# A change to a kernel

A Trainium2 kernel in Tile. Each change is traced through the code before it is run; then its result is given, and at the end why.

## The inputs

From the reference program:

~~~python
D_MODEL = 2048
BATCH = 1
SEQ = 256
DEPTH = 2
HEAD_DIM = 128
ROT_DIM = HEAD_DIM // 4
ROPE_THETA = 500000.0
NORM_EPS = 1e-6
D_FF = 4 * D_MODEL
D_PLE = 256
N_A_LAYERS = DEPTH // 2
N_B_LAYERS = DEPTH - N_A_LAYERS
QBLOCK = 128
NEG_INF = -1e30
FORCE_SCORE = 1e9
TINY = 1e-20
DILATED_GROUPS = ((128, 1), (512, 4), (2048, 16))
HEADS_PER_GROUP_A = D_MODEL // (2 * HEAD_DIM)
NSA_HEADS = D_MODEL // HEAD_DIM
NSA_KV_GROUPS = 4
CMP_LEN = 32
CMP_STRIDE = 16
CMP_HIDDEN = 2 * HEAD_DIM
SLC_LEN = 64
SLC_TOP_N = 16
WIN_LEN = 512
N_NSA_BRANCH = 3
kernel_name = "yoco_dilated_nsa_hybrid"
_drawn_inputs = setup_inputs
def setup_inputs(seed: int = 0) -> dict:
    key = jax.random.key(seed)
    ks = jax.random.split(key, 24)
    f32 = jnp.float32
    def nrm(k, shape, fan_in, scale=1.0):
        return jax.random.normal(k, shape, f32) * (scale * fan_in ** -0.5)
    def gain(k, shape):
        return 1.0 + 0.02 * jax.random.normal(k, shape, f32)
    GA = len(DILATED_GROUPS)
    a_in_cols = 3 * GA * HEADS_PER_GROUP_A * HEAD_DIM
    a_out_rows = HEADS_PER_GROUP_A * HEAD_DIM
    b_q_cols = NSA_HEADS * HEAD_DIM + N_NSA_BRANCH * NSA_HEADS
    kv_cols = 6 * NSA_KV_GROUPS * HEAD_DIM
    return {
        "x": jax.random.normal(ks[0], (BATCH, SEQ, D_MODEL), f32),
        "p": jax.random.normal(ks[1], (DEPTH, BATCH, SEQ, D_PLE), f32),
        "a_w_in": nrm(ks[2], (N_A_LAYERS, D_MODEL, a_in_cols), D_MODEL),
        "a_w_out": nrm(ks[3], (N_A_LAYERS, a_out_rows, D_MODEL), a_out_rows),
        "b_w_qg": nrm(ks[4], (N_B_LAYERS, D_MODEL, b_q_cols), D_MODEL),
        "b_w_out": nrm(ks[5], (N_B_LAYERS, NSA_HEADS * HEAD_DIM, D_MODEL), NSA_HEADS * HEAD_DIM),
        "kv_norm_g": gain(ks[6], (D_MODEL,)),
        "w_kv_shared": nrm(ks[7], (D_MODEL, kv_cols), D_MODEL),
        "cmp_pe_k": 0.1 * jax.random.normal(ks[8], (CMP_LEN, HEAD_DIM), f32),
        "cmp_w1_k": nrm(ks[9], (CMP_LEN * HEAD_DIM, CMP_HIDDEN), CMP_LEN * HEAD_DIM),
        "cmp_w2_k": nrm(ks[10], (CMP_HIDDEN, HEAD_DIM), CMP_HIDDEN, 2.0),
        "cmp_pe_v": 0.1 * jax.random.normal(ks[11], (CMP_LEN, HEAD_DIM), f32),
        "cmp_w1_v": nrm(ks[12], (CMP_LEN * HEAD_DIM, CMP_HIDDEN), CMP_LEN * HEAD_DIM),
        "cmp_w2_v": nrm(ks[13], (CMP_HIDDEN, HEAD_DIM), CMP_HIDDEN, 2.0),
        "attn_norm_g": gain(ks[14], (DEPTH, D_MODEL)),
        "mlp_norm_g": gain(ks[15], (DEPTH, D_MODEL)),
        "mlp_w1": nrm(ks[16], (DEPTH, D_MODEL, D_FF), D_MODEL),
        "mlp_w2": nrm(ks[17], (DEPTH, D_FF, D_MODEL), D_FF, 0.5),
        "ple_norm_g": gain(ks[18], (DEPTH, D_MODEL)),
        "ple_w_gate": nrm(ks[19], (DEPTH, D_MODEL, D_MODEL), D_MODEL),
        "ple_w_proj": nrm(ks[20], (DEPTH, D_PLE, D_MODEL), D_PLE, 0.5),
        "final_norm_g": gain(ks[21], (D_MODEL,)),
    }
def setup_inputs(seed=0):
    import zlib
    import numpy as np
    out = dict(_drawn_inputs(seed))
    spreads = {}
    factors = {'kv_norm_g': 6.148,
     'cmp_pe_k': 4.098,
     'attn_norm_g': 6.448,
     'mlp_norm_g': 3.634,
     'ple_norm_g': 64.0,
     'final_norm_g': 7.596,
     'cmp_pe_v': 8.0}
    for name, (base, spread) in spreads.items():
        noise = np.random.default_rng([zlib.crc32(name.encode()), seed]).standard_normal(out[name].shape)
        drawn = base * np.exp(spread * noise) if base else spread * noise
        out[name] = __import__('jax').numpy.asarray(drawn.astype(out[name].dtype))
    for name, factor in factors.items():
        out[name] = (out[name] * factor).astype(out[name].dtype)
    return out
~~~

## The kernel

This version passes the check below. Parts that the changes do not touch are left out, as marked.

~~~python
import math
from contextlib import ExitStack
import numpy as np
import concourse.bass as bass
import concourse.tile as tile
from concourse import mybir
from concourse._compat import with_exitstack
F32 = mybir.dt.float32
F32R = mybir.dt.float32r
AF = mybir.ActivationFunctionType
ALU = mybir.AluOpType
P = 128
D = 2048
T = 256
KT = D // P
DH = 128
EPS = 1e-6
SCALE = DH ** -0.5
NEG = -1e30
TINY = 1e-20
HA = 8
NGA = 3
HB = 16
GB = 4
NFB = 4
CH = 1024
ROPE_SWAP = [(j + 16) % 32 for j in range(32)]
DMA_AHEAD = 7
SPLIT_AHEAD = 3
RAW_BUFS, HI_BUFS, LO_BUFS = 4, 6, 5
G_ATTN, G_MLP, G_PLE, G_KV, G_FIN = 0, 2, 4, 6, 7
def f32(ap):
    return ap.bitcast(F32)
class Program:
    def __init__(self):
        self.steps, self.active, self.waiting, self.after = [], [], [], []
    def op(self, fn):
        self.steps.append((None, fn))
    def chunk(self, src, fn):
        self.steps.append((src, fn))
    def collect(self, fn):
        kept, self.steps = self.steps, []
        fn()
        got, self.steps = self.steps, kept
        return got
    def advance(self):
        started, self.waiting = self.waiting, []
        going = []
        for g in self.active + started:
            try:
                (self.after if next(g) == "tensor" else going).append(g)
            except StopIteration:
                pass
        self.active = going
    def finish_tensor(self):
        after, self.after = self.after, []
        for g in after:
            self.begin(g)
    def until(self, cond):
        for _ in range(100):
            if cond():
                return
            self.advance()
            self.finish_tensor()
        raise RuntimeError("a step waits for what no earlier step makes")
    def begin(self, g):
        try:
            next(g)
            self.active.append(g)
        except StopIteration:
            pass
    def run(self, load, copy, sub):
        srcs = [s for s, _ in self.steps if s is not None]
        raw, hi, lo = {}, {}, {}
        loaded = at = copied = subbed = 0
        for src, fn in self.steps:
            if src is None:
                g = fn()
                if g is not None:
                    self.begin(g)
                continue
            starting = at < KT // 2
            if starting:
                self.advance()
            ahead = max(0, min(SPLIT_AHEAD, at - KT // 2 + 2))
            while loaded < len(srcs) and loaded <= at + DMA_AHEAD:
                if loaded >= RAW_BUFS and loaded - RAW_BUFS >= subbed:
                    break
                raw[loaded] = load(loaded, srcs[loaded])
                loaded += 1
            while copied < loaded and copied <= at + ahead + (ahead > 0):
                hi[copied] = copy(raw[copied])
                copied += 1
            while subbed < copied and subbed <= at + ahead:
                lo[subbed] = sub(raw.pop(subbed), hi[subbed])
                subbed += 1
            if not starting:
                self.advance()
            self.waiting += fn(hi.pop(at), lo.pop(at)) or []
            self.finish_tensor()
            at += 1
        self.until(lambda: not self.active and not self.waiting)
@with_exitstack
def kernel_body(ctx: ExitStack, tc: tile.TileContext, a: dict, out: bass.AP):
    nc = tc.nc
    ctx.enter_context(tc.manual_schedule())
    prog = Program()
    const = ctx.enter_context(tc.tile_pool(name="const", bufs=1))
    xpool = ctx.enter_context(tc.tile_pool(name="x", bufs=1))
    stat = ctx.enter_context(tc.tile_pool(name="stat", bufs=2))
    tmp = ctx.enter_context(tc.tile_pool(name="tmp", bufs=2))
    xap = ctx.enter_context(tc.tile_pool(name="xa", bufs=KT))
    wpool = ctx.enter_context(tc.tile_pool(name="w", bufs=4))
    pspool = ctx.enter_context(tc.tile_pool(name="ps", bufs=1, space=bass.MemoryType.PSUM))
    cur = {}
    def open_pool(key):
        es = ExitStack()
        cur[key] = es.enter_context(tc.tile_pool(name=key, reuse_waits="tile", bufs=1))
        cur[key + "/es"] = es
    def close_pool(key):
        cur.pop(key)
        cur.pop(key + "/es").close()
    def bank():
        return pspool.tile([P, 512], F32, tag="mm", name="mm", bufs=4)
    def banks2():
        return pspool.tile([P, 2, 512], F32, tag="at", name="at", bufs=2)
    gains = const.tile([P, 8, KT], F32, name="gains")
    nc.sync.dma_start(gains, a["gains"])
    xp = [xpool.tile([P, 2 * T], F32, name=f"x{j}") for j in range(KT // 2)]
    x = [xp[k // 2][:, k % 2 * T:(k % 2 + 1) * T] for k in range(KT)]
    ones = const.tile([P, P], F32, name="ones")
    nc.vector.memset(ones, 1.0)
    ident = const.tile([P, P], F32, name="ident")
    ropeC = const.tile([32, T], F32, name="ropeC")
    ropeS = const.tile([32, T], F32, name="ropeS")
    pair = const.tile([P, 64], F32, name="pair")
    warm = const.tile([P, 1], F32, name="warm")
    nc.scalar.copy(warm, ones[:, :1])
    def load_x(j):
        nc.sync.dma_start(xp[j], a["xT"][:, j * 2 * T:(j + 1) * 2 * T])
    def load(n, src):
        t = wpool.tile([P, CH], F32, tag="raw", name="raw", bufs=RAW_BUFS)
        nc.sync.dma_start(t, src)
        if n < KT // 2 - 1:
            load_x(n + 1)
        return t
    def copy(t):
        hi = wpool.tile([P, CH], F32R, tag="hi", name="whi", bufs=HI_BUFS)
        nc.scalar.copy(hi, t)
        return hi
    def sub(t, hi):
        lo = wpool.tile([P, CH], F32R, tag="lo", name="wlo", bufs=LO_BUFS)
        nc.vector.tensor_sub(lo, t, f32(hi))
        return lo
    class Norm:
        def __init__(self):
            self.acc, self.n, self.done, self.r = None, 0, 0, None
        def square(self, k, eng=None):
            s = stat.tile([P, T], F32, tag="acc", name="acc") if self.n == 0 else \
                tmp.tile([P, T], F32, tag="sq", name="sq", bufs=3)
            if self.n == 0:
                self.acc = s
            if eng is None:
                nc.scalar.activation(s, x[k], AF.Square)
            else:
                eng.tensor_mul(s, x[k], x[k])
            self.n += 1
            return s
        def add(self, s, eng=None):
            if s is not self.acc:
                (eng or nc.vector).tensor_add(self.acc, self.acc, s)
            self.done += 1
        def column(self, parts):
            ps = banks2()[:, 0, :] if parity[0] else bank()
            for j in range(2):
                for i, p in enumerate(parts):
                    nc.tensor.matmul(ps[:, j:j + 1], p[:, j * P:(j + 1) * P], ones[:, :1],
                                     start=i == 0, stop=i == len(parts) - 1)
            return ps
        def root(self, ps):
            self.v, self.z = (stat.tile([P, 2], F32, tag=n, name=n) for n in ("sv", "sz"))
            nc.vector.tensor_scalar(self.v, ps[:, :2], 1.0 / D, EPS, op0=ALU.mult, op1=ALU.add)
            nc.scalar.activation(self.z, self.v, AF.Sqrt)
        def invert(self):
            v, z = self.v, self.z
            y, r = (stat.tile([P, 2], F32, tag=n, name=n) for n in ("sy", "col"))
            nc.vector.reciprocal(y, z)
            nc.vector.tensor_mul(z, y, y)
            nc.vector.scalar_tensor_tensor(z, z, -0.5, v, op0=ALU.mult, op1=ALU.mult)
            nc.vector.scalar_tensor_tensor(r, z, 1.5, y, op0=ALU.add, op1=ALU.mult)
            self.diag = stat.tile([P, T], F32, tag="diag", name="diag", bufs=1)
            for j in range(2):
                nc.vector.tensor_scalar_mul(self.diag[:, j * P:(j + 1) * P], ident, r[:, j:j + 1])
            self.col = r
        def spread(self, ps):
            nc.tensor.matmul(ps[:, 128:128 + T], ones, self.diag, start=True, stop=True)
            return ps[:, 128:128 + T]
        def factor(self, roped=False):
            while self.done < KT:
                yield
            yield "tensor"
            ps = self.column([self.acc])
            yield
            self.root(ps)
            yield
            self.invert()
            yield "tensor"
            rp = self.spread(ps)
            yield
            r = stat.tile([P, T], F32, tag="sr", name="sr", bufs=1)
            nc.scalar.copy(r, rp)
            if roped:
                yield
                self.rc = stat.tile([P, T], F32, tag="rc", name="rc", bufs=1)
                self.rs = stat.tile([32, T], F32, tag="rs", name="rs", bufs=1)
                nc.vector.tensor_mul(self.rs, r[:32, :], ropeS)
                nc.vector.tensor_copy(self.rc, r)
                nc.vector.tensor_mul(self.rc[:32, :], r[:32, :], ropeC)
            self.r = r
        @property
        def rb(self):
            return self.r
    def split_hi(k, gi):
        t = xap.tile([P, 2 * T], F32R, tag="xa", name="xa")
        nc.scalar.activation(t[:, :T], x[k], AF.Identity, scale=gains[:, gi, k:k + 1])
        return t
    def split_lo(t, k, gi):
        nc.vector.scalar_tensor_tensor(t[:, T:], x[k], gains[:, gi, k:k + 1], f32(t[:, :T]),
                                       op0=ALU.mult, op1=ALU.subtract)
    def split_x(k, gi, to):
        t = split_hi(k, gi)
        yield
        split_lo(t, k, gi)
        to[k] = t
    def renorm(k, gi, to, norm):
        t = split_hi(k, gi)
        s = norm.square(k)
        yield
        split_lo(t, k, gi)
        to[k] = t
        norm.add(s)
    def have(acts, k):
        prog.until(lambda: acts[k] is not None)
        return acts[k]
    def mm_tile(ps, hi, lo, col, rhs, first, last):
        nc.tensor.matmul(ps, hi[:, col:col + P], rhs, start=first, stop=False)
        nc.tensor.matmul(ps[:, :T], lo[:, col:col + P], rhs[:, :T], start=False, stop=last)
    def sum_halves(ps):
        s = tmp.tile([P, T], F32, tag="es", name="es", bufs=4)
        nc.scalar.copy(s, ps[:, :T])
        t = tmp.tile([P, T], F32, tag="et", name="et", bufs=7)
        nc.vector.tensor_add(t, ps[:, T:], s)
        return t
    parity = [0]
    def four_banks():
        parity[0] ^= 1
        if parity[0]:
            return [bank() for _ in range(4)]
        return [p[:, i, :] for p in (banks2(), banks2()) for i in range(2)]
    def delayed(g, n):
        for _ in range(n):
            yield
        yield from g
    def quad(src, nk, acts, done, hooks=None, single_ring=False, late=False):
        st = []
        for c in range(nk // 2):
            def step(hi, lo, c=c):
                if c == 0:
                    st.extend([bank() for _ in range(4)] if single_ring else four_banks())
                for i in range(2):
                    have(acts, 2 * c + i)
                for f in range(4):
                    for i in range(2):
                        k = 2 * c + i
                        mm_tile(st[f], hi, lo, i * 512 + f * P, acts[k], k == 0, k == nk - 1)
                if c < nk // 2 - 1:
                    return []
                return [delayed(done(f, st[f]), f // 2 if late else 0) for f in range(4)]
            prog.chunk(src(c), step)
            for fn in (hooks or {}).get(c, ()):
                prog.op(fn)
    def single(src, acts, done, mid=(), ring=bank, one_half=False):
        st = []
        for c in range(2):
            def step(hi, lo, c=c):
                if c == 0:
                    st.append(ring())
                for i in range(8):
                    k = 8 * c + i
                    if one_half:
                        xg, ps = have(acts, k), st[0][:, :T]
                        wh, wl = hi[:, i * P:(i + 1) * P], lo[:, i * P:(i + 1) * P]
                        nc.tensor.matmul(ps, wh, xg[:, :T], start=k == 0, stop=False)
                        nc.tensor.matmul(ps, wh, xg[:, T:], start=False, stop=False)
                        nc.tensor.matmul(ps, wl, xg[:, :T], start=False, stop=k == KT - 1)
                        continue
                    mm_tile(st[0], hi, lo, i * P, have(acts, k), k == 0, k == KT - 1)
                return [done(st[0])] if c else []
            prog.chunk(src(c), step)
            if c == 0:
                for fn in mid:
                    prog.op(fn)
    def token_major(src, acts, done, hooks=None, ring=bank):
        st = []
        for c in range(KT // 2):
            def step(hi, lo, c=c):
                if c == 0:
                    if ring is bank:
                        st.extend([bank(), bank()])
                    else:
                        b = banks2()
                        st.extend([b[:, 0, :], b[:, 1, :]])
                for i in range(2):
                    k = 2 * c + i
                    xg = have(acts, k)
                    wh, wl = hi[:, i * 512:(i + 1) * 512], lo[:, i * 512:(i + 1) * 512]
                    for j in range(2):
                        xh, xl = xg[:, j * P:(j + 1) * P], xg[:, T + j * P:T + (j + 1) * P]
                        nc.tensor.matmul(st[j], xh, wh, start=k == 0, stop=False)
                        nc.tensor.matmul(st[j], xl, wh, start=False, stop=False)
                        nc.tensor.matmul(st[j], xh, wl, start=False, stop=k == KT - 1)
                return [done(j, st[j]) for j in range(2)] if c == KT // 2 - 1 else []
            prog.chunk(src(c), step)
            for fn in (hooks or {}).get(c, ()):
                prog.op(fn)
    def to_head(ps, norm, dst, roped, mark, late=0):
        t = sum_halves(ps)
        for _ in range(1 + late):
            yield
        while norm.r is None:
            yield
        if callable(dst):
# ... lines 333 to 335 left out
        else:
            sh = tmp.tile([32, T], F32, tag="rsh", name="rsh", bufs=2)
# ... lines 338 to 341 left out
        mark()
    def split_to(dst, src):
        nc.scalar.copy(dst[:, :T], src)
        yield
        nc.vector.tensor_sub(dst[:, T:], src, f32(dst[:, :T]))
    def add_to_x(k, ps):
        nc.vector.tensor_add(x[k], ps[:, :T], x[k])
        nc.vector.tensor_add(x[k], ps[:, T:], x[k])
    def new_x():
        return [None] * KT
    def out_proj(src, nk, oT, gi, to, norm, hooks, single_ring):
        for q in range(4):
            def done(f, ps, q=q):
                add_to_x(4 * q + f, ps)
                yield
                yield from renorm(4 * q + f, gi, to, norm)
            quad(lambda c, q=q: src[q * (nk // 2) + c], nk, oT, done, hooks if q == 0 else None,
                 single_ring and q == 0, True)
            if q == 0 and single_ring:
                prog.op(lambda: parity.__setitem__(0, 1))
    def mlp(layer, xg, norm, to, norm2):
        for b in range(NFB):
            h = [None] * 16
            for q in range(4):
                def done(f, ps, q=q, h=h):
                    t = sum_halves(ps)
                    yield
                    while norm.r is None:
                        yield
                    nc.vector.scalar_tensor_tensor(t, t, 0.0, norm.rb, op0=ALU.max, op1=ALU.mult)
                    yield
                    nc.scalar.activation(t, t, AF.Square)
                    ht = cur["h"].tile([P, 2 * T], F32R, tag="h", name="h", bufs=20)
                    yield from split_to(ht, t)
                    h[4 * q + f] = ht
                base = layer * 128 + (b * 4 + q) * 8
                quad(lambda c, base=base: a["w1"][base + c], KT, xg, done,
                     {4: [norm.factor]} if b == 0 and q == 0 else None, late=True)
            for q in range(4):
                def done(f, ps, q=q, b=b):
                    k = 4 * q + f
                    add_to_x(k, ps)
                    if b == NFB - 1:
                        yield
                        yield from renorm(k, G_PLE + layer, to, norm2)
                base = layer * 128 + (b * 4 + q) * 8
                quad(lambda c, base=base: a["w2"][base + c], 16, h, done, late=True)
    def load_p(layer, to):
        for k in range(2):
            s = cur["h"].tile([P, T], F32, tag="ps", name="ps", bufs=2)
            nc.gpsimd.dma_start(s, a["pT"][layer][:, k * T:(k + 1) * T])
            t = cur["h"].tile([P, 2 * T], F32R, tag="pg", name="pg", bufs=2)
            yield
            yield from split_to(t, s)
            to[k] = t
    def ple(layer, pg, xg, norm, nxt, norm2, last):
        pj = [None] * KT
        def last_gate(ps):
            k = KT - 1
            prog.until(lambda: norm2.done == k)
            t = tmp.tile([P, T], F32, tag="et", name="et", bufs=7)
            nc.vector.tensor_mul(t, ps[:, :T], norm.rb)
            nc.scalar.activation(t, t, AF.Sigmoid)
            nc.scalar.activation(warm, ones[:, :1], AF.Sqrt)
            nc.vector.tensor_mul(t, t, pj[k])
            nc.vector.tensor_add(x[k], x[k], t)
            s = norm2.square(k, nc.vector)
            col = norm2.column([norm2.acc, s])
            norm2.root(col)
            nc.scalar.activation(x[k], x[k], AF.Identity, scale=gains[:, G_FIN, k:k + 1])
            norm2.invert()
            r = norm2.spread(col)
            for j in range(KT // 2):
                x2 = xp[j].rearrange("p (n t) -> p n t", t=T)
                nc.vector.tensor_mul(x2, x2, r[:, None, :].to_broadcast([P, 2, T]))
                (nc.sync, nc.scalar)[j % 2].dma_start(out[:, 2 * j * T:(2 * j + 2) * T], xp[j])
            return
            yield
        def gate_done(k, ps):
            t = sum_halves(ps)
            for _ in range(k % 4 // 2):
                yield
            while norm.r is None:
                yield
            nc.vector.tensor_mul(t, t, norm.rb)
            yield
            nc.scalar.activation(t, t, AF.Sigmoid)
            yield
            nc.vector.tensor_mul(t, t, pj[k])
            nc.vector.tensor_add(x[k], x[k], t)
            yield
            if last or k < 12:
                s = norm2.square(k)
                if last:
                    nc.scalar.activation(x[k], x[k], AF.Identity, scale=gains[:, G_FIN, k:k + 1])
                yield
                norm2.add(s)
            else:
                yield from renorm(k, G_KV, nxt, norm2)
        for q in range(4):
            def proj_done(f, ps, q=q):
                s = tmp.tile([P, T], F32, tag="es", name="es", bufs=4)
                nc.scalar.copy(s, ps[:, :T])
                t = cur["h"].tile([P, T], F32, tag="pj", name="pj", bufs=8)
                nc.vector.tensor_add(t, ps[:, T:], s)
                pj[4 * q + f] = t
                return
                yield
            quad(lambda c, q=q: a["w_proj"][layer * 4 + q], 2, pg, proj_done)
            hooks = {4: [norm.factor]} if q == 0 else {}
            if q == 3 and not last:
                for c in range(6):
                    hooks[c] = [lambda k=k: split_x(k, G_KV, nxt) for k in (2 * c, 2 * c + 1)]
            if q == 3 and last:
                for f in range(4):
                    single(lambda c, f=f: a["w_gl"][2 * f + c], xg,
                           (lambda ps, k=12 + f: gate_done(k, ps)) if f < 3 else last_gate,
                           ring=lambda: banks2()[:, 0, :], one_half=f == 3)
            else:
                quad(lambda c, q=q: a["w_gate"][layer * 32 + q * 8 + c], KT, xg,
                     lambda f, ps, q=q: gate_done(4 * q + f, ps), hooks)
    n_a0, n_m0, n_p0, n_b1, n_m1, n_p1, n_fin = (Norm() for _ in range(7))
    x_a0, x_m0, x_p0, x_kv, x_a1, x_m1, x_p1 = (new_x() for _ in range(7))
    def start0():
        load_x(0)
        open_pool("A")
        pa = cur["A"]
        cur["mA0"] = pa.tile([P, NGA * P], F32, name="mA0")
        cur["mA1"] = pa.tile([P, NGA * T], F32, name="mA1")
    def tables():
        nc.gpsimd.dma_start(ident, a["ident"])
        nc.vector.tensor_add(pair, ident[:, :64], ident[:, 64:])
        nc.gpsimd.dma_start(ropeC, a["ropeC"])
        nc.gpsimd.dma_start(ropeS, a["ropeS"])
        nc.gpsimd.dma_start(cur["mA0"], a["mA0"])
        nc.gpsimd.dma_start(cur["mA1"], a["mA1"])
    prog.op(start0)
    def start_x(k):
        yield from split_x(k, G_ATTN, x_a0)
        s = n_a0.square(k, nc.gpsimd)
        n_a0.add(s, nc.gpsimd)
    prog.op(lambda: start_x(0))
    prog.op(lambda: start_x(1))
    qk, va, ready = {}, {}, {}
    oT = [None] * HA
    def qk_done(h, i, ps):
        if i == 0:
            qk[h] = cur["A"].tile([P, 6 * T], F32, tag="qk", name="qk", bufs=2)
            ready[h] = 0
        def mark():
            ready[h] += 1
        yield from to_head(ps, n_a0, qk[h][:, i * T:(i + 1) * T], True, mark)
    def v_done(u, j, ps):
        if j == 0:
            va[u] = cur["A"].tile([P, 2, 512], F32, tag="va", name="va", bufs=3)
        while n_a0.r is None:
            yield
        nc.scalar.activation(va[u][:, j, :], ps, AF.Identity, scale=n_a0.col[:, j:j + 1])
        ready["v", u, j] = True
    sm = {}
    def a_scores(h):
        prog.until(lambda: ready.get(h) == 6)
        sb = banks2()
        flat, s0 = sb.rearrange("p a b -> p (a b)"), bank()
        for g in range(NGA):
            q, k = qk[h][:, g * T:(g + 1) * T], qk[h][:, (3 + g) * T:(4 + g) * T]
            nc.tensor.matmul(s0[:, g * P:(g + 1) * P], q[:, :P], k[:, :P], start=True, stop=True)
            nc.tensor.matmul(flat[:, g * T:(g + 1) * T], q[:, P:], k, start=True, stop=True)
        yield
        pa = cur["A"]
        p = pa.tile([P, NGA * (P + T)], F32, tag="p", name="p")
        s4 = pa.tile([P, 4], F32, tag="s4", name="s4", bufs=2)
        lo, parts = 0, []
        for j, (src, mask) in enumerate(((s0, cur["mA0"]), (flat, cur["mA1"]))):
            w = mask.shape[1]
            parts.append(p[:, lo:lo + w])
            nc.vector.tensor_tensor_reduce(out=parts[j], in0=src[:, :w], in1=mask, scale=-SCALE, scalar=3e38,
                                           op0=ALU.add, op1=ALU.min, accum_out=s4[:, j:j + 1])
            lo += w
        yield
        for j, d in enumerate(parts):
            nc.scalar.activation(d, d, AF.Exp, bias=s4[:, j:j + 1], scale=-1.0, accum_out=s4[:, 2 + j:3 + j])
        yield
        nc.vector.reciprocal(s4[:, 2:4], s4[:, 2:4])
        for j, d in enumerate(parts):
            nc.vector.tensor_scalar_mul(d, d, s4[:, 2 + j:3 + j])
        sm[h] = p
    def a_transpose(h):
        prog.until(lambda: h in sm)
        p = sm.pop(h)
        sb = banks2()
        flat, t0 = sb.rearrange("p a b -> p (a b)"), bank()
        w = NGA * P
        for g in range(NGA):
            nc.tensor.transpose(flat[:, g * T:g * T + P], p[:, g * P:(g + 1) * P], ident)
            nc.tensor.transpose(flat[:, g * T + P:(g + 1) * T], p[:, w + g * T:w + g * T + P], ident)
        for g in range(NGA):
            nc.tensor.transpose(t0[:, g * P:(g + 1) * P], p[:, w + g * T + P:w + (g + 1) * T], ident)
        yield
        pt = cur["A"].tile([P, NGA * (P + T)], F32, tag="pt", name="pt", bufs=2)
        nc.scalar.copy(pt[:, :NGA * T], flat[:, :NGA * T])
        nc.vector.tensor_copy(pt[:, NGA * T:], t0[:, :w])
        sm[h, "T"] = pt
    def a_pv(h, wide=False):
        units = {divmod(3 * h + g, 4)[0] for g in range(NGA)}
        prog.until(lambda: (h, "T") in sm and all(("v", u, 1) in ready for u in units))
        pt = sm.pop((h, "T"))
        pv = banks2()[:, 0, :] if wide else bank()
        for j in range(2):
            for g in range(NGA):
                u, c = divmod(3 * h + g, 4)
                v = va[u][:, j, c * P:(c + 1) * P]
                if j == 0:
                    nc.tensor.matmul(pv[:, :T], v, pt[:, g * T:(g + 1) * T], start=g == 0, stop=False)
                else:
                    nc.tensor.matmul(pv[:, P:T], v, pt[:, NGA * T + g * P:NGA * T + (g + 1) * P], start=False,
                                     stop=g == NGA - 1)
        yield
        o = cur["A"].tile([P, 2 * T], F32R, tag="oT", name="oT", bufs=HA)
        yield from split_to(o, pv[:, :T])
        oT[h] = o
    def v_unit(u, hooks=None, ring=bank):
        token_major(lambda c: a["w_v"][u * 8 + c], x_a0, lambda j, ps: v_done(u, j, ps), hooks, ring)
    v_unit(0, {**{c: [lambda k=k: start_x(k) for k in (2 * c + 2, 2 * c + 3)] for c in range(7)},
               7: [tables, lambda: n_a0.factor(True)]}, banks2)
    for h in range(HA):
        for i in range(6):
            single(lambda c, h=h, i=i: a["w_qk"][(h * 6 + i) * 2 + c], x_a0,
                   lambda ps, h=h, i=i: qk_done(h, i, ps),
                   [lambda h=h: a_scores(h - 1)] if h and i == 1 else
                   [lambda h=h: a_transpose(h - 1)] if h and i == 3 else ())
            if 0 < h < HA - 1 and i == 4:
                prog.op(lambda h=h: a_pv(h - 1))
        u = (1, 2, None, 3, 4, None, None, 5)[h]
# ... lines 576 to 589 left out
    def start1():
        while x_kv[KT - 1] is None or n_b1.r is None:
            yield
        close_pool("h")
# ... lines 594 to 599 left out
        kvt["vc"] = pb.tile([P, 2, GB * DH], F32R, name="vc")
        nc.gpsimd.memset(f32(kvt["vc"]), 0.0)
        kvt["m0"] = pb.tile([P, P], F32, name="m0")
        kvt["m1"] = pb.tile([P, T], F32, name="m1")
        kvt["mc"] = pb.tile([P, 2, 2, 16], F32, name="mc")
# ... lines 605 to 607 left out
        kvt["gs"] = pb.tile([P, 2, 64], F32, name="gs")
        for j in range(2):
            kvt["pc", j] = pb.tile([P, 2, P], F32, name=f"pc{j}")
            nc.gpsimd.memset(kvt["pc", j], 0.0)
        for n in ("w2_k", "w2_v"):
            zt[n] = pb.tile([P, 2, DH], F32, name=n)
            nc.gpsimd.dma_start(zt[n], a[n])
        for n in ("rcC", "rcS"):
            zt[n] = pb.tile([64, 32], F32, name=n)
# ... lines 617 to 619 left out
        for n in ("rk", "rv"):
            zt[n] = pc.tile([P, GB * T], F32, name=n)
        for j in range(2):
            zt["z", j] = pc.tile([P, 8, 2, GB, 16], F32R, name=f"z{j}")
            nc.gpsimd.memset(f32(zt["z", j]), 0.0)
        for n in ("pe_k", "pe_v"):
            zt[n] = pc.tile([P, 32], F32, name=n)
            nc.gpsimd.dma_start(zt[n], a[n])
    KW = 16 + 2 * T
    def k_or_o():
        return cur["O"].tile([P, 2 * KW], F32R, tag="ko", name="ko", bufs=HB // 2)
    def kt(g, part):
        return kvt["k", g][:, part * KW:(part + 1) * KW]
    def kt_blocks(g, part, i):
        return kt(g, part)[:, 16:].rearrange("p (j n t) -> p j n t", j=2, n=2)[:, :, i, :]
    def raw_quad(n, i, hooks=None):
        def done(f, ps):
            def mark():
                ready[n] = ready.get(n, 0) + 1
            yield from to_head(ps, n_b1, lambda: zt[n][:, f * T:(f + 1) * T], False, mark, f)
        quad(lambda c: a["w_kv"][i * 8 + c], KT, x_kv, done, hooks)
    def key_quad(n, i, which, hooks=None):
        def done(f, ps):
            t = tmp.tile([P, T], F32, tag="et", name="et", bufs=7)
            yield from to_head(ps, n_b1, t, True, lambda: None, 2 * f)
            t2 = t.rearrange("p (j t) -> p j t", j=2)
            yield
            nc.scalar.copy(kt_blocks(f, 0, which), t2)
            yield
            nc.vector.tensor_sub(kt_blocks(f, 1, which), t2, f32(kt_blocks(f, 0, which)))
            ready[n] = ready.get(n, 0) + 1
        quad(lambda c: a["w_kv"][i * 8 + c], KT, x_kv, done, hooks)
    def value_unit(n, i, hooks=None):
        def done(j, ps):
            col = n_b1.col[:, j:j + 1]
            if (n, 0) not in kvt:
                value_tiles(n, cur["S"])
            if j:
                nc.scalar.activation(kvt[n, 1], ps, AF.Identity, scale=col)
            else:
                v = kvt[n, 0]
                nc.scalar.activation(v[:, 0], ps, AF.Identity, scale=col)
                yield
                nc.vector.scalar_tensor_tensor(v[:, 1], ps, col, f32(v[:, 0]), op0=ALU.mult, op1=ALU.subtract)
            ready[n, j] = True
        token_major(lambda c: a["w_kv"][i * 8 + c], x_kv, done, hooks, banks2)
    def z_group(n, b):
        prog.until(lambda: ready.get("r" + n) == GB)
        raw, pe, z = zt["r" + n], zt["pe_" + n], zt["z", b % 2]
        zf = cur["C"].tile([P, GB, 15, 8], F32, tag="zf", name="zf", bufs=2)
        part = list(raw.ap[0])
        win = bass.AP(tensor=raw.tensor, offset=raw.offset + 8 * b, ap=[part, [T, GB], [16, 15], [1, 8]])
        for g in range(GB):
            nc.vector.tensor_add(zf[:, g], win[:, g],
# ... lines 674 to 676 left out
        for g in range(GB):
            nc.scalar.copy(h4[:, g], zf[:, g])
        yield
        for g in range(GB):
            nc.vector.tensor_sub(l4[:, g], zf[:, g], f32(h4[:, g]))
        ready["z", n, b] = True
    def compress(n, ring, then):
        st = []
        for c in range(8):
            def step(hi, lo, c=c):
                b = c // 2
                prog.until(lambda: ("z", n, b) in ready)
                z = zt["z", b % 2]
                if c == 0:
                    st.append(ring()[:, :256])
                for i in range(4):
                    zl = z[:, 4 * (c % 2) + i].rearrange("p a g n -> p (a g n)")
                    cols = slice(i * 256, (i + 1) * 256)
                    nc.tensor.matmul(st[0], zl, hi[:, cols], start=c == 0 and i == 0, stop=False)
                    nc.tensor.matmul(st[0], zl, lo[:, cols], start=False, stop=c == 7 and i == 3)
                return [gelu(n, st[0])] if c == 7 else []
            prog.chunk(a["w_c1"][(0 if n == "k" else 8) + c], step)
            if c % 2 == 1:
                m, b = (n, c // 2 + 2) if c < 5 else (then, c // 2 - 2)
                if m:
                    prog.op(lambda m=m, b=b: z_group(m, b))
    def gelu(n, ps):
        s = tmp.tile([P, T], F32, tag="et", name="et", bufs=7)
        nc.scalar.copy(s, ps)
        yield "tensor"
        y = bank()[:64, :256]
        nc.tensor.matmul(y, pair, s, start=True, stop=True)
        yield
        t = tmp.tile([64, T], F32, tag="et", name="et", bufs=7)
        u = tmp.tile([64, T], F32, tag="et", name="et", bufs=7)
# ... lines 712 to 724 left out
        uT = cur["B"].tile([P, P], F32, name="uT", tag="uT", bufs=2)
        nc.scalar.copy(uT, ps[:, :P])
        yield "tensor"
        yield from (comp_k(uT) if n == "k" else comp_v(uT))
    def comp_k(uT):
        ps = bank()
# ... lines 731 to 734 left out
        kc = cur["B"].tile([64, DH], F32, name="kc")
        nc.scalar.mul(kc, ps[:64, :DH], 0.5)
        yield
        w = cur["B"].tile([64, 32], F32, name="kcr")
# ... lines 739 to 746 left out
        for g in range(GB):
            nc.scalar.copy(kt(g, 0)[:, :16], ps[:, 16 * g:16 * g + 16])
        yield
        for g in range(GB):
            nc.vector.tensor_sub(kt(g, 1)[:, :16], ps[:, 16 * g:16 * g + 16], f32(kt(g, 0)[:, :16]))
        ready["kc"] = True
    def comp_v(uT):
        ps = bank()
        for g in range(GB):
            for k in range(2):
                nc.tensor.matmul(ps[:16, g * DH:(g + 1) * DH], uT[:, k * 64 + 16 * g:k * 64 + 16 * g + 16],
                                 zt["w2_v"][:, k, :], start=k == 0, stop=k == 1)
        yield
        v = kvt["vc"]
        nc.scalar.mul(v[:16, 0], ps[:16, :], 0.5)
        yield
        nc.vector.scalar_tensor_tensor(v[:16, 1], ps[:16, :], 0.5, f32(v[:16, 0]), op0=ALU.mult, op1=ALU.subtract)
        ready["vc"] = True
    def zipped(one, two):
        for i in range(max(len(one), len(two))):
            prog.steps += one[i] if i < len(one) else []
            prog.steps += two[i] if i < len(two) else []
    def by_chunk(steps):
        out = []
        for s in steps:
            if s[0] is not None:
                out.append([])
            out[-1].append(s)
        return out
    def both(f, g):
        zipped(by_chunk(prog.collect(f)), by_chunk(prog.collect(g)))
# ... lines 778 to 785 left out
    def value_tiles(n, pool):
        kvt[n, 0] = pool.tile([P, 2, GB * DH], F32R, name=n + "0")
        kvt[n, 1] = pool.tile([P, GB * DH], F32, name=n + "1")
    def start_heads():
        close_pool("C")
        open_pool("S")
    prog.op(start_heads)
    def pt_tile():
        return cur["S"].tile([P, 6 * T], F32R, tag="pt", name="pt", bufs=1)
    def q_tile():
        return cur["S"].tile([P, 2 * T], F32R, tag="qT", name="qT", bufs=1)
    def gates(hi, lo):
        def go():
            hi3, lo3 = (f32(t).rearrange("p (k c) -> p k c", c=64) for t in (hi, lo))
            w = []
            for t in (pt_tile(), q_tile()):
                t4 = t.rearrange("p (k a c) -> p k a c", a=2, c=64)
                k0 = len(w)
                w += [t[:, k * P:(k + 1) * P] for k in range(t4.shape[1])]
                nc.scalar.copy(t4[:, :, 0, :], hi3[:, k0:len(w)])
                nc.vector.tensor_copy(t4[:, :, 1, :], lo3[:, k0:len(w)])
            yield "tensor"
# ... lines 808 to 825 left out
    def q_done(h, ps):
        t = tmp.tile([P, T], F32, tag="et", name="et", bufs=7)
        sh = tmp.tile([32, T], F32, tag="rsh", name="rsh", bufs=2)
        nc.vector.tensor_mul(t, ps[:, :T], n_b1.rc)
        nc.vector.stream_shuffle(sh, ps[:32, :T], ROPE_SWAP)
        nc.vector.tensor_mul(sh, sh, n_b1.rs)
        nc.vector.tensor_add(t[:32, :], t[:32, :], sh)
        yield
        d = q_tile()
        nc.scalar.copy(d[:, :T], t)
        nc.vector.tensor_sub(d[:, T:], t, f32(d[:, :T]))
        qT[h] = d
    def b_scores(h, ring=bank):
        prog.until(lambda: h in qT and "kc" in ready)
        g = h // 4
        q = qT.pop(h)
        first = ring()
        if ring is not bank:
            first = first[:, 0, :]
        sc = banks2().rearrange("p a b -> p (a b)")
# ... lines 846 to 854 left out
        p = ps.tile([P, 3 * T], F32, tag="p", name="p", bufs=2)
        nm = ps.tile([P, 6], F32, tag="nm", name="nm", bufs=3)
        sums = ps.tile([P, 3, 2], F32, tag="sums", name="sums", bufs=3)
        ce = ps.tile([P, 32], F32, tag="ce", name="ce", bufs=3)
# ... lines 859 to 861 left out
        parts = ((0, ce[:, :16], first[:, :16], kvt["mc"][:, 0, 0, :]),
# ... lines 863 to 866 left out
                 (5, two(p[:, 2 * T:]), late[:, :, 1, :], two(kvt["m1"])))
        for i, dst, src, mask in parts:
            nc.vector.tensor_tensor_reduce(out=dst, in0=src, in1=mask, scale=-SCALE, scalar=3e38,
                                           op0=ALU.add, op1=ALU.min, accum_out=nm[:, i:i + 1])
        yield
        sums2 = sums.rearrange("p b j -> p (b j)")
        for i, dst, src, mask in parts:
            nc.scalar.activation(dst, dst, AF.Exp, bias=nm[:, i:i + 1], scale=-1.0,
                                 **({"accum_out": sums2[:, i:i + 1]} if i > 1 else {}))
        yield
        while "gs" not in ready:
# ... lines 878 to 890 left out
    def b_transpose(h):
        prog.until(lambda: ("b", h) in sm)
        p = sm.pop(("b", h))
        pc = kvt["pc", h % 2]
        tr = banks2().rearrange("p a b -> p (a b)")
        for i, src in enumerate((p[:, :P], p[:, T:T + P], p[:, P:T], p[:, 2 * T:2 * T + P],
                                 pc[:, 0, :], pc[:, 1, :], p[:, T + P:2 * T], p[:, 2 * T + P:])):
            nc.tensor.transpose(tr[:, i * P:(i + 1) * P], src, ident)
        yield
        pt = pt_tile().rearrange("p (b a t) -> p b a t", b=3, a=2)
        pl = cur["S"].tile([P, T], F32, tag="pl", name="pl", bufs=1)
        early = tr[:, :3 * T].rearrange("p (b t) -> p b t", b=3)
        nc.scalar.copy(pt[:, :, 0, :], early)
        nc.scalar.copy(pl, tr[:, 3 * T:])
        yield
        nc.vector.tensor_sub(pt[:, :, 1, :], early, f32(pt[:, :, 0, :]))
# ... lines 907 to 909 left out
    def b_pv(h, wide=False):
        prog.until(lambda: ("bT", h) in sm and "vc" in ready)
        g = h // 4
        pt, pl = sm.pop(("bT", h))
        pv = (banks2()[:, 0, :] if wide else bank())[:, :T]
        c = slice(g * DH, (g + 1) * DH)
        for b, v in enumerate((kvt["vs", 0], kvt["vw", 0], kvt["vc"])):
            for vp, pp in ((0, 0), (0, 1), (1, 0)):
                nc.tensor.matmul(pv, v[:, vp, c], pt[:, b, pp, :], start=b == vp == pp == 0,
                                 stop=b == 2 and vp == 1)
            if b < 2:
                nc.tensor.matmul(pv[:, P:], kvt[("vs", "vw")[b], 1][:, c], pl[:, b * P:(b + 1) * P],
# ... lines 922 to 928 left out
    for h in range(HB):
        mid = [lambda h=h: b_pv(h - 4)] if h >= 4 else []
        if h >= 3:
            mid.append(lambda h=h: b_transpose(h - 3))
# ... lines 933 to 946 left out
    ple(1, p1, x_p1, n_p1, None, n_fin, True)
    prog.run(load, copy, sub)
    close_pool("h")
def _quads(w):
    k, n = w.shape
    return w.reshape(k // 256, 2, P, n // 512, 512).transpose(3, 0, 2, 1, 4).reshape(-1, P, CH)
def _singles(w):
    n = w.shape[1] // P
    return w.reshape(2, 8, P, n, P).transpose(3, 0, 2, 1, 4).reshape(-1, P, CH)
def _feature_major(v):
    k = v.shape[1]
    return v.T.reshape(k // P, P, -1).transpose(1, 0, 2).reshape(P, -1)
def _tables():
# ... lines 960 to 962 left out
    def cs(pos):
        ang = pos.astype(f)[:, None] * inv[None, :]
        c, s = np.cos(ang).astype(f), np.sin(ang).astype(f)
        return np.concatenate([c, c], 1), np.concatenate([-s, s], 1)
# ... lines 967 to 969 left out
    c, s = cs(np.tile(cmp_pos, GB))
# ... lines 971 to 983 left out
def _layout(i):
    a = dict(_tables())
    a["xT"] = _feature_major(i["x"][0])
    a["pT"] = np.stack([_feature_major(i["p"][l, 0]) for l in range(2)])
    gains = [i["attn_norm_g"][0], i["attn_norm_g"][1], i["mlp_norm_g"][0], i["mlp_norm_g"][1],
             i["ple_norm_g"][0], i["ple_norm_g"][1], i["kv_norm_g"], i["final_norm_g"]]
    a["gains"] = np.stack([g.reshape(KT, P).T for g in gains], 1)
    w = i["a_w_in"][0].reshape(D, 3, NGA, HA, DH)
    a["w_qk"] = _singles(w[:, :2].transpose(0, 3, 1, 2, 4).reshape(D, -1))
# ... lines 993 to 1002 left out
    gate = np.concatenate([qg[:, HB * DH:], np.zeros((D, 64 - 3 * HB), np.float32)], 1)
    a["w_g"] = gate.reshape(KT, P, 64).transpose(1, 0, 2).reshape(P, CH)
    a["w_oB"] = _quads(i["b_w_out"][0])
    a["w_c1"] = np.concatenate([i[n].reshape(8, 4, P, 256).transpose(0, 2, 1, 3).reshape(8, P, CH)
                                for n in ("cmp_w1_k", "cmp_w1_v")])
    for n in ("k", "v"):
# ... lines 1009 to 1011 left out
def kernel(**inputs):
# ... lines 1013 to 1019 left out
    args = {n: nc.dram_tensor(f"in_{n}", v.shape, _mybir.dt.from_np(v.dtype), kind="ExternalInput").ap()
            for n, v in laid.items()}
    out = nc.dram_tensor("out_0", (P, KT * T), F32, kind="ExternalOutput").ap()
# ... lines 1023 to 1028 left out
~~~

## The check

Each version is built for the chip and then run in the instruction-level simulator with its race detector on. The run must end, and the outputs must be finite and agree with the reference within bounds. A version can fail by a data race, a semaphore race, a deadlock, NaN or inf, wrong values, a read of memory that it has not written, or a refusal by the build. The simulator fills memory that was never written with NaN and refuses most reads of bytes that still belong to an earlier tile. Tile gives a tile its slot at its first write; tiles of one tag take their slots in the order in which the code first writes them, while other ready work may be reordered; a deadlock over slots is found when the kernel is built.

## Change 1, to the kernel above

~~~diff
--- before.py
+++ after.py
@@ -89,10 +89,10 @@
                 raw[loaded] = load(loaded, srcs[loaded])
                 loaded += 1
             while copied < loaded and copied <= at + ahead + (ahead > 0):
-                hi[copied] = copy(raw[copied])
+                hi[copied] = copy(copied, raw[copied])
                 copied += 1
             while subbed < copied and subbed <= at + ahead:
-                lo[subbed] = sub(raw.pop(subbed), hi[subbed])
+                lo[subbed] = sub(subbed, raw.pop(subbed), hi[subbed])
                 subbed += 1
             if not starting:
                 self.advance()
@@ -125,7 +125,7 @@
     def banks2():
         return pspool.tile([P, 2, 512], F32, tag="at", name="at", bufs=2)
     gains = const.tile([P, 8, KT], F32, name="gains")
-    nc.sync.dma_start(gains, a["gains"])
+    nc.scalar.dma_start(gains, a["gains"])
     xp = [xpool.tile([P, 2 * T], F32, name=f"x{j}") for j in range(KT // 2)]
     x = [xp[k // 2][:, k % 2 * T:(k % 2 + 1) * T] for k in range(KT)]
     ones = const.tile([P, P], F32, name="ones")
@@ -136,21 +136,29 @@
     pair = const.tile([P, 64], F32, name="pair")
     warm = const.tile([P, 1], F32, name="warm")
     nc.scalar.copy(warm, ones[:, :1])
-    def load_x(j):
-        nc.sync.dma_start(xp[j], a["xT"][:, j * 2 * T:(j + 1) * 2 * T])
+    def load_x(j, half=None):
+        c = slice(0, 2 * T) if half is None else slice(half * T, (half + 1) * T)
+        nc.sync.dma_start(xp[j][:, c], a["xT"][:, j * 2 * T:(j + 1) * 2 * T][:, c])
     def load(n, src):
         t = wpool.tile([P, CH], F32, tag="raw", name="raw", bufs=RAW_BUFS)
-        nc.sync.dma_start(t, src)
+        for c in pieces(n):
+            nc.sync.dma_start(t[:, c], src[:, c])
+            if n == 0 and c.start == 0:
+                load_x(0, 1)
         if n < KT // 2 - 1:
             load_x(n + 1)
         return t
-    def copy(t):
+    def pieces(n):
+        return [slice(0, CH // 2), slice(CH // 2, CH)] if n == 0 else [slice(0, CH)]
+    def copy(n, t):
         hi = wpool.tile([P, CH], F32R, tag="hi", name="whi", bufs=HI_BUFS)
-        nc.scalar.copy(hi, t)
+        for c in pieces(n):
+            nc.scalar.copy(hi[:, c], t[:, c])
         return hi
-    def sub(t, hi):
+    def sub(n, t, hi):
         lo = wpool.tile([P, CH], F32R, tag="lo", name="wlo", bufs=LO_BUFS)
-        nc.vector.tensor_sub(lo, t, f32(hi))
+        for c in pieces(n):
+            nc.vector.tensor_sub(lo[:, c], t[:, c], f32(hi)[:, c])
         return lo
     class Norm:
         def __init__(self):
@@ -463,7 +471,7 @@
     n_a0, n_m0, n_p0, n_b1, n_m1, n_p1, n_fin = (Norm() for _ in range(7))
     x_a0, x_m0, x_p0, x_kv, x_a1, x_m1, x_p1 = (new_x() for _ in range(7))
     def start0():
-        load_x(0)
+        load_x(0, 0)
         open_pool("A")
         pa = cur["A"]
         cur["mA0"] = pa.tile([P, NGA * P], F32, name="mA0")
~~~

### Trace

1. The diff, hunk by hunk.
   - `run`: passes the chunk index into `copy` and `sub`. Tags `raw`, `hi`, `lo` keep their counts.
   - `gains` load moves from the sync queue to the scalar queue. It touches the SBUF tile `gains` [128, 8, 16].
   - `load_x(j, half=None)`: optional half-column load into `xp[j]`.
   - `load`: chunk 0 arrives in two DMAs, with `load_x(0, 1)` between them.
   - `pieces(n)`: two slices of 512 for n = 0, otherwise one slice of 1024.
   - `copy(n, t)` and `sub(n, t, hi)`: run per piece.
   - `start0`: `load_x(0, 0)` instead of the whole `xp[0]`.

2. Call signatures. `copy(copied, raw[copied])` meets `def copy(n, t)`, and `sub(subbed, raw.pop(subbed), hi[subbed])` meets `def sub(n, t, hi)`. `prog.run(load, copy, sub)` passes the same functions. `pieces` is defined after `load` in the body, but it is a closure name of `kernel_body`, read only when `prog.run` calls `load` near the end. It is bound by then. `load_x` in other places: `load_x(n + 1)` with `half=None`, and `start0`. No printed caller breaks.

3. Who writes `xp[0]`? `start0` is the first op, so `load_x(0, 0)` is traced first: `c = slice(0, 256)`, destination `xp[0][:, 0:256]`, source `a["xT"][:, 0:512][:, 0:256]`. Shapes are [128, 256] on both sides. The second half comes from `load(0, ...)` with c.start == 0: `c = slice(256, 512)`, destination `xp[0][:, 256:512]`, source columns 256:512. Together they cover all 512 columns, once each.

4. Is `x[1]` read before its load is traced? The steps run in list order: `start0`, then `start_x(0)`, then `start_x(1)`, then the first chunk of `v_unit(0)`. For an op, `run` calls `g = fn()` and then `begin(g)`, which executes `next(g)` at once. For `start_x(0)` that runs `split_x` up to its yield, so `split_hi(0, G_ATTN)` emits `nc.scalar.activation(t[:, :T], x[0], ...)`. This reads `xp[0][:, 0:256]`, already written by step 3's first DMA. `begin` for `start_x(1)` then runs `split_hi(1, G_ATTN)`, which reads `x[1]`, which is `xp[0][:, 256:512]`. Where is `load_x(0, 1)` at that moment? It sits in `load(0, ...)`, called only in the first chunk step, after both ops. Does anything start chunk loads earlier? `prog.op(start0)` and both `start_x` ops precede `v_unit(0, ...)` in the code, and `load` is called only in the chunk branch of `run`, since `if src is None: ... continue`.

5. Can `begin` delay that read? `start_x` is a generator function; `prog.op(lambda: start_x(1))` returns the generator; `begin` does `next(g)`. The body's first statement is `yield from split_x(...)`, whose first statement is `t = split_hi(k, gi)`, with the first `yield` after it. So the activation on `x[1]` is emitted inside `begin`, before the loop reaches the first chunk.

6. Does the scheduler put the later-traced DMA first? Tile tracks dependences by access history in trace order: a read traced before a write becomes a WAR edge, so the DMA of the second half waits for the activation. The body also enters `tc.manual_schedule()`, which points to the written order being kept. Either way the activation on `x[1]` has no earlier writer for those bytes. In the version before, `load_x(0)` in `start0` wrote all of `xp[0]` ahead of both ops; the change removes exactly that coverage.

7. Could another line write columns 256:512 of `xp[0]` first? `xp` tiles come from `xpool` with `bufs=1` and separate names. The printed writers of `x[k]` are `add_to_x`, `gate_done` and `last_gate`, all much later. `load_x(n + 1)` starts at j = 1. So nothing writes `x[1]` before the activation. Its input is never-written SBUF: [128, 256] fp32 in 128 partitions.

8. What does the check do with it? Such memory is filled with NaN. The tile's slot is already given by the first half's write, so the read is of the tile's own space, but of bytes nobody wrote. This is a read of memory never written. Had the read gone through, the split `t[:, :T]` would hold NaN and carry it into the matmuls of `w_v`; that is the same fault seen later.

9. The other places. `gains` on the scalar queue: ACT is an HWDGE issuer, as the Trainium skill's DMA page says, and a plain fp32 load needs no cast. Its reader is `split_hi`'s scale operand on the same engine; issue from the scalar queue does not complete the DMA, but Tile's semaphore covers a DMA-to-ACT read. Traced order is write, then read, so `gains` closes.

10. Chunk 0 in pieces: slices 0:512 and 512:1024. Raw, `hi` and `lo` are each written over all 1024 columns, by `copy` pieces before `sub` pieces. `f32(hi)[:, c]` bitcasts between 4-byte types, so columns keep their index. Trip n = 7 has one slice 0:1024 and `load_x` stops at n + 1 = 7, so `xp[1]` to `xp[7]` are loaded as before. Slot order for `raw` is set by the first piece's DMA, still in n order. These close.

11. Are `xp[1]` onward affected? `start_x(2)` and `start_x(3)` are hooks after chunk c = 0, and `load(0)` issues `load_x(1)` before that, so only `x[1]` is exposed.

12. Forecast. The pieces, the queue move and the signatures close. The one fault is the order of `start_x(1)` against `load_x(0, 1)`: `split_hi(1, G_ATTN)` is emitted from `begin` before the first chunk calls `load`, so it reads `xp[0][:, 256:512]` unwritten on every schedule. That is met as a read of never-written memory, ahead of any NaN at an output.

Verdict before the run: it reads memory that it has not written, or goes out of bounds (chance of passing: 4 in 100).

### Result

The version read memory that it had not written, or went out of bounds.

~~~text
RuntimeError: Attempt to read data for sbuf tensor x0_80 (id: 7) accessed memory that's uninitialized
~~~

## Trying a fix

Steps 4 to 7 found this fault: `x0_80` in the message is likely `xp[0]`, named `x0`, whose columns 256:512 are `x[1]`. A repair must emit `split_hi(1, G_ATTN)` after `load_x(0, 1)` but before chunk 0's matmuls, keeping the interleaved DMAs.

~~~diff
--- before.py
+++ after.py
@@ -490,5 +490,5 @@
         n_a0.add(s, nc.gpsimd)
     prog.op(lambda: start_x(0))
-    prog.op(lambda: start_x(1))
+    prog.op(lambda: delayed(start_x(1), 2))
     qk, va, ready = {}, {}, {}
     oT = [None] * HA
~~~

`begin` consumes the first yield of `delayed`, and the `advance` ahead of chunk 0's loads consumes the second. `have(acts, 1)` then drives `start_x(1)` after `load(0)` and before the matmuls. One yield would be too few. `start_x(0)` still squares first, `start_x(1)` finishes before the hooks begin `start_x(2)`, and no tile count changes. The remaining risk is a fault in the split DMAs or queue move that the stop concealed; their ranges appear complete. Chance of passing: 94 in 100.

The patched version passed the check.

The pass confirms the cause and the count of two yields in this order; the patched version was not run on a chip. The patch cures the fault and keeps the interleaved DMAs. It gives up emitting the split of `x[1]` before chunk 0's `copy` and `sub`. The try's words "before chunk 0's matmuls" and "before the matmuls" are too wide: in `token_major`, `have(acts, 1)` is called after the matmuls for k = 0, so `split_hi(1, G_ATTN)` comes after those and before the matmuls for k = 1, the first that read `x_a0[1]`. The 2 is tied to the number of `advance` calls before `load`, so an added one would bring the fault back. The printed code shows no other place to mend.

## Why change 1 failed

A read must be emitted after the write of its bytes, because dependency tracking makes it wait only for writes already traced. The message shows a read of unwritten bytes in `x0_80`; the emission order comes from the code. Before the change, the whole-tile `load_x(0)` in `start0` protected these columns. By the failing order a chip would also feed the activation bytes the kernel had not loaded, so `x_a0[1]` would be wrong there (not run).

The trace in hindsight. The forecast was right. Step 4 decided it, by setting the op order beside the place of `load_x(0, 1)`; step 5 confirmed that `split_hi` precedes the first `yield`.

Step 7 is false in one place: "The printed writers of `x[k]` are `add_to_x`, `gate_done` and `last_gate`, all much later". `load_x` is a printed writer too, and step 7 itself goes on to `load_x(n + 1)`; its conclusion stands, because none of these writes columns 256:512 before the activation.

Step 9 is incomplete where it says of `gains` "Its reader is `split_hi`'s scale operand on the same engine": `split_lo` also reads `gains[:, gi, k:k + 1]`, on the vector engine. The step's conclusion stands, because that read too is traced after the load and Tile orders it.

Step 6 left a doubt about manual scheduling, but its finding holds on either reading, and the message settles it for this run. The patched version keeps the scalar-queue `gains` load and the pieces of chunk 0, which steps 9 and 10 had closed.

To carry over. When a load is split and one part moves into a callback that runs later, find the first emitted reader of each part, including code a generator runs before its first `yield`, and check that the part's DMA is emitted earlier.
